# A change to a kernel

A Trainium2 kernel in Tile. Each change is traced through the code before it is run; then its result is given, and at the end why.

## The inputs

From the reference program:

~~~python
D_MODEL = 1024
BATCH = 1
SEQ = 256
DEPTH = 2
HG_HEADS = 4
HG_DK = 128
HG_DV = 128
HG_WIDTH = HG_HEADS * HG_DV
HG_CHUNK = 64
DA_HEADS = 4
DA_HEAD_DIM = 64
DA_V_DIM = 2 * DA_HEAD_DIM
DA_WIDTH = DA_HEADS * DA_V_DIM
Q_BLOCK = 128
D_FF = 2816
N_EXPERTS = 8
TOP_K = 2
D_FF_EXPERT = 3584
N_DENSE = (DEPTH + 1) // 2
N_MOE = DEPTH // 2
ADA_CHUNKS = 6
EPS = 1e-6
IN_SIZES = (HG_HEADS * HG_DK, HG_HEADS * HG_DK, HG_WIDTH, HG_WIDTH,
            DA_HEADS * 2 * DA_HEAD_DIM, DA_HEADS * 2 * DA_HEAD_DIM, DA_WIDTH,
            D_MODEL, D_MODEL)
D_IN = sum(IN_SIZES)
kernel_name = "hybrid_hgrn2_diffattn_moe_adaln"
_drawn_inputs = setup_inputs
def setup_inputs(seed: int = 0) -> dict:
    key = jax.random.key(seed)
    ks = jax.random.split(key, 24)
    f32 = jnp.float32
    D = D_MODEL
    def nrm(k, shape, scale):
        return jax.random.normal(k, shape, f32) * scale
    def gain(k, shape):
        return 1.0 + 0.05 * jax.random.normal(k, shape, f32)
    return {
        "x": nrm(ks[0], (BATCH, SEQ, D), 1.0),
        "c": nrm(ks[1], (BATCH, D), 1.0),
        "ada_w": nrm(ks[2], (DEPTH, D, ADA_CHUNKS * D), 0.5 * D ** -0.5),
        "ada_b": nrm(ks[3], (DEPTH, ADA_CHUNKS * D), 0.02),
        "norm_mix_g": gain(ks[4], (DEPTH, D)),
        "norm_ffn_g": gain(ks[5], (DEPTH, D)),
        "w_in": nrm(ks[6], (DEPTH, D, D_IN), D ** -0.5),
        "hgrn_lb_logits": nrm(ks[7], (DEPTH, HG_HEADS * HG_DK), 0.5),
        "hgrn_norm_g": gain(ks[8], (DEPTH, HG_DV)),
        "da_qnorm_g": gain(ks[9], (DEPTH, DA_HEAD_DIM)),
        "da_knorm_g": gain(ks[10], (DEPTH, DA_HEAD_DIM)),
        "da_lambda": nrm(ks[11], (DEPTH, 4, DA_HEAD_DIM), 0.1),
        "da_subln_g": gain(ks[12], (DEPTH, DA_V_DIM)),
        "w_branch_a": nrm(ks[13], (DEPTH, HG_WIDTH, D), HG_WIDTH ** -0.5),
        "w_branch_b": nrm(ks[14], (DEPTH, DA_WIDTH, D), DA_WIDTH ** -0.5),
        "w_out": nrm(ks[15], (DEPTH, D, D), D ** -0.5),
        "ffn_w1": nrm(ks[16], (N_DENSE, D, D_FF), D ** -0.5),
        "ffn_w3": nrm(ks[17], (N_DENSE, D, D_FF), D ** -0.5),
        "ffn_w2": nrm(ks[18], (N_DENSE, D_FF, D), D_FF ** -0.5),
        "moe_router": nrm(ks[19], (N_MOE, D, N_EXPERTS), D ** -0.5),
        "moe_w1": nrm(ks[20], (N_MOE, N_EXPERTS, D, D_FF_EXPERT), D ** -0.5),
        "moe_w3": nrm(ks[21], (N_MOE, N_EXPERTS, D, D_FF_EXPERT), D ** -0.5),
        "moe_w2": nrm(ks[22], (N_MOE, N_EXPERTS, D_FF_EXPERT, D), D_FF_EXPERT ** -0.5),
    }
def setup_inputs(seed=0):
    import zlib
    import numpy as np
    out = dict(_drawn_inputs(seed))
    spreads = {}
    factors = {'hgrn_norm_g': 4.492,
     'da_qnorm_g': 5.262,
     'da_knorm_g': 4.406,
     'da_lambda': 2.669,
     'da_subln_g': 4.607}
    for name, (base, spread) in spreads.items():
        noise = np.random.default_rng([zlib.crc32(name.encode()), seed]).standard_normal(out[name].shape)
        drawn = base * np.exp(spread * noise) if base else spread * noise
        out[name] = __import__('jax').numpy.asarray(drawn.astype(out[name].dtype))
    for name, factor in factors.items():
        out[name] = (out[name] * factor).astype(out[name].dtype)
    return out
~~~

## The kernel

This version passes the check below. Parts that the changes do not touch are left out, as marked.

~~~python
import math
from contextlib import ExitStack, contextmanager, nullcontext
import concourse.bass as bass
import concourse.tile as tile
from concourse import mybir
from concourse._compat import with_exitstack
F32 = mybir.dt.float32
F32R = mybir.dt.float32r
U8 = mybir.dt.uint8
U32 = mybir.dt.uint32
I32 = mybir.dt.int32
AF = mybir.ActivationFunctionType
ALU = mybir.AluOpType
AX = mybir.AxisListType
P = 128
D = 1024
S = 256
NT = S // P
KD = D // P
DEPTH = 2
HEADS = 4
HD = 64
DFF = 2816
DFE = 3584
NE = 8
EPS = 1e-6
LEVELS = (1, 2, 4, 8, 16, 32, 64)
# ... lines 28 to 34 stand in the diff
ORDER = ("rfsiqktgvao3b012", "rfgqktsvai2ob103")
ADA = {(0, 0): "tttttttt", (0, 1): "vvvvtvvv", (0, 2): "vvvtvvvv", (1, 0): "vvvvvvvv", (1, 1): "vvvvvvvv", (1, 2): "vtvvvvvv"}
QUEUES = (((0, 1), (0, 2)), ((1, 0), (1, 1)), ((1, 2),), ())
RATES = (1, 3, 3, 1)
DELAYS = (2, 8, 4, 0)
SLOTS = {"mix": {"r": 7, "a": 6}, "ffn": {"r": 12}}
@with_exitstack
def hybrid_trunk(ctx: ExitStack, tc: tile.TileContext, x, c, ada_w, ada_b, norm_mix_g, norm_ffn_g, w_in, lb_logits,
                 hgrn_norm_g, qnorm_g, knorm_g, da_lambda, subln_g, w_branch_a, w_branch_b, w_out, ffn_w1, ffn_w3,
                 ffn_w2, moe_router, moe_w1, moe_w3, moe_w2, k_ident, k_alibi, k_levels, k_upper, k_iota,
                 out, upto=99):
    nc = tc.nc
    v_, s_, g_, t_ = nc.vector, nc.scalar, nc.gpsimd, nc.tensor
    PSUM = bass.MemoryType.PSUM
    const = ctx.enter_context(tc.tile_pool(name="const", bufs=1))
    keep = ctx.enter_context(tc.tile_pool(name="keep", bufs=2))
    hp = ctx.enter_context(tc.tile_pool(name="hp", bufs=4))
    gp = ctx.enter_context(tc.tile_pool(name="gp", bufs=4))
    rawp = ctx.enter_context(tc.tile_pool(name="rawp", bufs=RAW_BUFS))
    splp = ctx.enter_context(tc.tile_pool(name="splp", bufs=SPLIT_BUFS))
# ... lines 55 to 61 left out
    def nm(s):
        uid[0] += 1
        return f"{s}_{uid[0]}"
    def w4(name, dt=F32, tag="r"):
        if tag == "h":
            return hp.tile([P, 1024], dt, tag="h", name=nm(name))
        if tag == "g":
            return gp.tile([P, 4 * (S + 2)], dt, tag="g", name=nm(name))[:, :1024]
        return phase[0].tile([P, 1024], dt, tag=tag, name=nm(name), bufs=SLOTS[phase[1]][tag])
    turn_mm = [0]
    def mm():
        turn_mm[0] += 1
        if turn_mm[0] % 3 == 0 and turn_mm[0] > 0:
            return adp.tile([P, 512], F32, tag="mm3", name=nm("mm"))
        return mmp.tile([P, 512], F32, tag="mm", name=nm("mm"))
    def ms():
        return msp.tile([P, 512], F32, tag="ms", name=nm("ms"))
    phase = [None, None]
    def at():
        return atp.tile([P, 512], F32, tag="at", name=nm("at"))
    def small(shape, name, dt=F32, bufs=None, pool=None):
        return (pool or phase[0]).tile(shape, dt, tag=name, name=nm(name), **({"bufs": bufs} if bufs else {}))
    @contextmanager
    def new_phase(name):
        with tc.tile_pool(name=nm(name), bufs=2) as pool:
            phase[:] = [pool, name]
            yield
# ... lines 89 to 91 left out
    def load(src, raw=None, **dims):
        if raw is None:
            raw = rawp.tile([P, 2048], F32, tag="raw", name=nm("raw"))
        if dims:
            n = src.shape[1] * src.shape[2]
            ins = nc.sync.dma_start(raw[:, :n].rearrange("p (k f) -> p k f", **dims), src)
            first_load.append(ins.ins)
        else:
            nc.sync.dma_start(raw, src)
        return raw
# ... lines 102 to 105 left out
    def split(r):
        dims = list(r.shape[1:])
        n = 1
        for d in dims:
            n *= d
        wh = splp.tile([P, 1024], F32R, tag="wh", name=nm("wh"))[:, :n]
        wl = splp.tile([P, 1024], F32R, tag="wl", name=nm("wl"))[:, :n]
        if len(dims) == 2:
            wh, wl = (q.rearrange("p (a b) -> p a b", a=dims[0]) for q in (wh, wl))
        for op, pieces in zip("ad", PIECES[phase[1]]):
            for i in range(pieces):
                c = slice(i * r.shape[1] // pieces, (i + 1) * r.shape[1] // pieces)
                if op == "a":
                    s_.activation(wh[:, c], r[:, c], AF.Copy)
                else:
                    v_.tensor_tensor(wl[:, c], r[:, c], wh[:, c].bitcast(F32), op=ALU.subtract)
        return wh, wl
    def cols_src(w, k0, c0, nk, ncols):
        return w[k0 * P:(k0 + nk) * P, c0:c0 + ncols].rearrange("(k p) f -> p k f", p=P)
    def three(ps, xh, xl, wh, wl, first, last, x_is_moving):
        for i, (a, b) in enumerate(((xh, wh), (xh, wl), (xl, wh))):
            lhs, rhs = (b, a) if x_is_moving else (a, b)
            t_.matmul(ps, lhsT=lhs, rhs=rhs, start=first and i == 0, stop=last and i == 2)
    xT = [const.tile([P, 4, S], F32, name=f"xT{h}") for h in range(2)]
    ident = const.tile([P, P], F32, name="ident")
# ... lines 131 to 143 left out
    for r0, src in ((R_QN, qnorm_g), (R_KN, knorm_g)):
        for half in range(2):
# ... lines 146 to 156 left out
    def ada_steps(l, r):
        got = {}
        wv = ada_w[l].rearrange("(p k) f -> k p f", k=KD)[:, :, r * 2048:(r + 1) * 2048]
        bias = bcol[:, l * 48 + r * 16:l * 48 + r * 16 + 16].rearrange("p (q j) -> p q j", j=4)
        halves = 2 if (l, r) == (0, 0) else 1
        w = 512 // halves
        def step(k):
            if k == 0:
                got["ps"] = [adp.tile([P, 512], F32, tag="ada", name=nm("ada"))] + [at() for _ in range(halves - 1)]
# ... lines 166 to 169 left out
            if k == KD - 1 and halves == 2:
                raw = rawp.tile([P, 2048], F32, tag="raw", name=nm("raw"))
# ... lines 172 to 174 left out
            else:
                raw = load(wv[k])
# ... lines 177 to 186 left out
            for h, acc in enumerate(got["ps"]):
# ... lines 188 to 190 left out
                if k == KD - 1:
                    row, ps = got["row"], ms()
                    v_.tensor_copy(row[:, h * w:(h + 1) * w], acc[:, :w])
                    js = range(h * 4 // halves, (h + 1) * 4 // halves)
                    for i, j in enumerate(js):
                        t_.transpose(ps[:, i * P:(i + 1) * P], row[:, j * P:(j + 1) * P], ident)
                    js = slice(js[0], js[-1] + 1)
# ... lines 198 to 233 left out
    def norm_T(rb, gain, sc, sh, xr=None):
        gm = small([P, KD], "gm", pool=keep)
        hs, ls = ([w4(n, F32R, "h").rearrange("p (k t) -> p k t", k=4) for _ in range(2)] for n in ("hh", "hl"))
        for part in ((0, 1), (2, 3)) if xr else ((0, 1, 2, 3),):
            js = slice(part[0], part[-1] + 1)
            gv, scv, av = (q.rearrange("p (h i) -> p h i", i=4)[:, :, js] for q in (gm, sc, gain))
            v_.scalar_tensor_tensor(gv, scv, 1.0, av, op0=ALU.add, op1=ALU.mult)
            for k in [4 * h + i for h in range(2) for i in part]:
                h, i = k // 4, k % 4
                hi, lo = hs[h], ls[h]
# ... lines 244 to 255 left out
    def proj_T(w, c0, xh, xl, nk, evac, ncols, order=None):
        cw, n_ = 512 if nk == 4 else 256, xh[0].shape[2]
        for b0 in range(0, ncols, cw):
            ps = {}
            for k0 in range(0, nk, 8):
                kn = min(8, nk - k0)
                raw = load(cols_src(w, k0, c0 + b0, kn, cw), k=kn)[:, :kn * cw].rearrange("p (k f) -> p k f", k=kn)
                fill()
                uw = cw // 2
                for u in range(2):
                    wh, wl = split(raw[:, :, u * uw:(u + 1) * uw])
                    for g in range(uw // P):
# ... lines 268 to 270 left out
                        for n, k in enumerate(order or range(kn)):
                            kk = k0 + k
# ... lines 273 to 276 left out
    def proj_N(w, c0, xh, xl, evac):
        ps = [mm() for _ in range(NT)]
        for k0 in range(0, KD, 4):
            raw = load(cols_src(w, k0, c0, 4, 512), k=4)
            fill()
            for h in range(2):
                wh, wl = split(raw[:, h * 1024:(h + 1) * 1024])
                for t in range(NT):
                    tok = slice(t * P, (t + 1) * P)
                    for k in range(2):
                        kk = k0 + 2 * h + k
# ... lines 288 to 337 left out
    v_.tensor_tensor(lmx, lb0, lb1, op=ALU.max)
# ... lines 339 to 357 left out
        hi = heads(w4("oh", F32R, tag))
        lo = heads(w4("ol", F32R, tag))
# ... lines 360 to 377 left out
    def mixer(l, norm, early, rb):
# ... lines 379 to 384 left out
        def parts(early_too=False):
# ... lines 386 to 448 left out
        def scores():
# ... lines 450 to 459 left out
            used = 0
            for li, H in enumerate(LEVELS):
# ... lines 462 to 464 left out
                first, second = pairs(kq, H)[:, :, 0, :], pairs(q, H)[:, :, 1, :]
# ... lines 466 to 502 left out
        def attention(bq):
# ... lines 504 to 507 left out
            nk = (bq + 1) * P
            po = ms()
            for hp in range(HEADS // 2):
                pr = small([P, 2, 2, S], "pr")
                for cc in range(2):
                    ps = at().rearrange("p (h s) -> p h s", h=2)[:, :, :nk]
                    rows_ = slice(cc * HD, (cc + 1) * HD)
# ... lines 515 to 529 left out
                for i in range(2):
# ... lines 531 to 534 left out
                    pt = at()
# ... lines 536 to 557 left out
        yh, yl = [], []
        for i in range(2):
            a, bb = gates[0][i], gates[1][i]
            hi, lo = heads(w4("yh", F32R, "h")), heads(w4("yl", F32R, "h"))
# ... lines 562 to 573 left out
    def unnormed(gain, sc, sh):
        gm = small([P, KD], "gmu", pool=keep, bufs=1)
        v_.scalar_tensor_tensor(gm, sc, 1.0, gain, op0=ALU.add, op1=ALU.mult)
        hs, ls = ([gp.tile([P, 4 * (S + 2)], F32R, tag="g", name=nm(n)).rearrange("p (k t) -> p k t", k=4) for _ in range(2)]
                  for n in ("xh", "xl"))
        for h in range(2):
            hi, lo, b = hs[h][:, :, S:], ls[h][:, :, S:], sh[:, 4 * h:4 * h + 4].unsqueeze(2).broadcast_to((P, 4, 2))
            s_.activation(hi, b, AF.Copy)
            v_.tensor_tensor(lo, b, hi.bitcast(F32), op=ALU.subtract)
        def then(g, xk):
            hi, lo = (q[g // 4][:, g % 4, :S] for q in (hs, ls))
# ... lines 585 to 600 left out
    def dense_ffn(early, rb, norm, l):
        scaled = scaler(rb)
        hh, hl = [], []
        for g0 in range(0, DFF // P, 2):
# ... lines 605 to 610 left out
            sa = small([P, 2, S], "sa")
            hi, lo = (q[-1][:, g0 % 4:g0 % 4 + 2, :] for q in (hh, hl))
            def ev_s(g, ps, sa=sa):
                z, b = scaled(ps)
                s_.activation(sa[:, g, :], z, AF.Silu, bias=b)
            proj_T(ffn_w1[0], g0 * P, xh, xl, KD, ev_s, 256)
            def ev_u(g, ps, sa=sa, hi=hi, lo=lo):
                if ps.shape[1] > S:
                    z, b = scaled(ps)
                    v_.scalar_tensor_tensor(sa[:, g, :], z, b, sa[:, g, :], op0=ALU.add, op1=ALU.mult)
                else:
                    v_.tensor_tensor(sa[:, g, :], sa[:, g, :], ps, op=ALU.mult)
                s_.activation(hi[:, g, :], sa[:, g, :], AF.Copy)
                v_.tensor_tensor(lo[:, g, :], sa[:, g, :], hi[:, g, :].bitcast(F32), op=ALU.subtract)
            proj_T(ffn_w3[0], g0 * P, xh, xl, KD, ev_u, 256)
# ... lines 626 to 632 left out
    def natural(t, j, ps):
        for k in range(4):
            t_.transpose(ps[:, k * P:(k + 1) * P], xT[j][:, k, t * P:(t + 1) * P], ident)
    def store(xs):
        for t in range(NT):
            nc.sync.dma_start(out[0, t * P:(t + 1) * P, :], xs[t])
    def moe(y, l, pdp):
        gain, sc, sh = pcol[:, R_FFN + 8 * l:R_FFN + 8 * l + 8], ada[l, 2]["col"][:, 0:8], ada[l, 1]["col"][:, 8:16]
        gm = small([P, KD], "gm", pool=keep)
        v_.scalar_tensor_tensor(gm, sc, 1.0, gain, op0=ALU.add, op1=ALU.mult)
        rg = small([P, KD, NE], "rg", bufs=1)
        v_.tensor_tensor(rg, router, gm.unsqueeze(2).broadcast_to((P, KD, NE)), op=ALU.mult)
        rsh = small([P, KD, NE], "rsh", bufs=1)
        v_.tensor_tensor(rsh, router, sh.unsqueeze(2).broadcast_to((P, KD, NE)), op=ALU.mult)
        rsum = small([P, NE], "rsum", bufs=1)
        v_.tensor_reduce(rsum, rsh.rearrange("p k e -> p e k"), axis=AX.X, op=ALU.add)
        ps = at()
        t_.matmul(ps[:, :NE], lhsT=ones, rhs=rsum, start=True, stop=True)
        rc = small([P, NE], "rc", bufs=1)
        v_.tensor_copy(rc, ps[:, :NE])
        row = small([P, 512], "sa")
        nc.sync.dma_start(row, ada_b[l, 4096:].rearrange("(q f) -> q f", q=4).unsqueeze(1).broadcast_to((4, 32, 512)))
        v_.tensor_tensor(row, row, ada[l, 2]["row"], op=ALU.add)
        grow = small([P, 512], "sa")[:2 * 32, :]
        nc.sync.dma_start(grow, norm_ffn_g[l].rearrange("(q f) -> q f", q=2).unsqueeze(1).broadcast_to((2, 32, 512)))
        v_.scalar_tensor_tensor(grow, row[:2 * 32, :], 1.0, grow, op0=ALU.add, op1=ALU.mult)
        gmb = to_bcast(grow, 0, w4("gmb", tag="g"))
        g2b = to_bcast(row, 2, small([P, D], "g2b", bufs=1))
        lp = [ms() for _ in range(NT)]
        xs = [small([P, D], "xs") for _ in range(NT)]
        xg = [small([P, D], "xg") for _ in range(NT)]
        def turn(j):
            fs = slice(j * 512, (j + 1) * 512)
            for t in range(NT):
                ps = mm() if j else at()
                natural(t, j, ps)
                s_.activation(xs[t][:, fs], ps, AF.Copy)
                v_.tensor_tensor(xg[t][:, fs], ps, gmb[:, fs], op=ALU.mult)
        acc, ev_x = residual_T(lambda: ada[l, 1]["col"][:, 0:8])
        def ev_r(g, ps):
            ev_x(g, ps)
            for t in range(NT):
                t_.matmul(lp[t][:, :NE], lhsT=xT[g // 4][:, g % 4, t * P:(t + 1) * P], rhs=rg[:, g, :],
                          start=g == 0, stop=g == KD - 1)
            if g == 3:
                turn(0)
        proj_T(w_out[l], 0, y[0], y[1], KD, ev_r, D)
        if SW == 0:
            turn(1)
        r = rows_rstd(acc, lp[0][:, NE:NE + NT])
        if SW == 1:
            turn(1)
        lg = small([P, NT, NE], "lg", bufs=1)
        m8 = small([P, NT, NE], "m8", bufs=1)
        i8 = small([P, NT, NE], "i8", U32, bufs=1)
        for t in range(NT):
            v_.scalar_tensor_tensor(lg[:, t, :], lp[t][:, :NE], r[:, t:t + 1], rc, op0=ALU.mult, op1=ALU.add)
            v_.max(m8[:, t, :], lg[:, t, :])
            v_.max_index(i8[:, t, :], m8[:, t, :], lg[:, t, :])
        if SW == 2:
            turn(1)
        fi = small([P, NT, 2], "fi", bufs=1)
        v_.tensor_scalar(fi, i8[:, :, 0:2], 1.0, None, op0=ALU.add)
        oh = small([P, NT * 2, NE], "oh", bufs=1)
        v_.tensor_tensor(oh, iota[:, :NE].unsqueeze(1).broadcast_to((P, NT * 2, NE)),
                         fi.rearrange("p t i -> p (t i)").unsqueeze(2).broadcast_to((P, NT * 2, NE)), op=ALU.is_equal)
        ohv = oh.rearrange("p (t i) e -> p t i e", i=2)
        mask = small([P, NT, NE], "mask", bufs=1)
        v_.tensor_tensor(mask, ohv[:, :, 0, :], ohv[:, :, 1, :], op=ALU.add)
        ps, count = at(), mm()
        maskv = mask.rearrange("p t e -> p (t e)")
        t_.matmul(ps[:, 0:16], lhsT=upper, rhs=maskv, start=True, stop=False)
        t_.matmul(ps[:, 8:16], lhsT=ones, rhs=mask[:, 0, :], start=False, stop=True)
        t_.matmul(count[:, :16], lhsT=ones, rhs=maskv, start=True, stop=True)
        if SW == 3:
            turn(1)
        posm = small([P, NT, NE], "posm", bufs=1)
# ... lines 710 to 718 stand in the diff
        s_.activation(dl, dl, AF.Exp)
        v_.tensor_scalar(wt[:, :, 0:1], dl, 1.0, None, op0=ALU.add)
        v_.reciprocal(wt[:, :, 0:1], wt[:, :, 0:1])
        v_.tensor_tensor(wt[:, :, 1:2], wt[:, :, 0:1], dl, op=ALU.mult)
        v_.tensor_tensor(oh, oh, wt.rearrange("p t i -> p (t i)").unsqueeze(2).broadcast_to((P, NT * 2, NE)), op=ALU.mult)
        comb = small([P, NT, NE], "comb", bufs=1)
# ... lines 725 to 936 stand in the diff
    def late_constants():
        nc.sync.dma_start(upper, k_upper)
        nc.sync.dma_start(iota, k_iota)
        nc.sync.dma_start(router, moe_router[0].rearrange("(k p) e -> p k e", p=P))
    lams = []
    def lambdas():
        lamv = w4("lamv")
        nc.sync.dma_start(lamv[:, :DEPTH * 4 * HD], da_lambda.rearrange("l f d -> (l f d)").partition_broadcast(P))
        lprod = w4("lprod")[:, :2 * DEPTH * HD].rearrange("p (n d) -> p n d", d=HD)
        lv = lamv[:, :DEPTH * 4 * HD].rearrange("p (n b d) -> p n b d", b=2, d=HD)
        v_.tensor_tensor(lprod, lv[:, :, 0, :], lv[:, :, 1, :], op=ALU.mult)
        lsum = const.tile([P, 2 * DEPTH], F32, name="lsum")
        v_.tensor_reduce(lsum, lprod, axis=AX.X, op=ALU.add)
        lexp = const.tile([P, 2 * DEPTH], F32, name="lexp")
        s_.activation(lexp, lsum, AF.Exp)
        for l in range(DEPTH):
            lam = const.tile([P, 1], F32, name=f"lam{l}")
            v_.tensor_tensor(lam, lexp[:, 2 * l:2 * l + 1], lexp[:, 2 * l + 1:2 * l + 2], op=ALU.subtract)
            v_.tensor_scalar(lam, lam, 0.8 - 0.6 * math.exp(-0.3 * l), None, op0=ALU.add)
            lams.append(lam)
# ... lines 957 to 960 left out
    for l in range(DEPTH):
        if upto <= 2 * l:
            break
        if l == 0:
            fillers.append(lambdas)
# ... lines 966 to 975 left out
        def end_of_mixer(then=None):
            acc, ev_x = residual_T(lambda: ada[l, 1]["col"][:, 0:8], then)
            proj_T(w_out[l], 0, y[0], y[1], KD, ev_x, D)
# ... lines 979 to 982 left out
        if l % 2 == 0:
            with new_phase("ffn"):
                gain = pcol[:, R_FFN + 8 * l:R_FFN + 8 * l + 8]
                sc, sh = ada[l, 2]["col"][:, 0:8], ada[l, 1]["col"][:, 8:16]
                early, then = unnormed(gain, sc, sh)
                acc = end_of_mixer(then)
                queue(*QUEUES[2 * l + 1])
                if l == 0:
                    fillers.append(late_constants)
                filling[:] = -DELAYS[2 * l + 1], RATES[2 * l + 1]
                rb = in_sbuf(norm_rows(acc))
                acc, early = dense_ffn(early, rb, lambda: norm_T(rb, gain, sc, sh), l)
                while fillers:
                    fillers.pop(0)()
        else:
            before_experts.close()
            turn_mm[0] = -(1 << 30)
            with tc.tile_pool(name="pdp", bufs=2, space=PSUM) as pdp, new_phase("moe"):
                moe(y, l, pdp)
    if upto < 4:
        before_experts.close()
        with new_phase("moe"):
            xs = []
            for t in range(NT):
                xs.append(small([P, D], "xs"))
                for j in range(2):
                    ps = at()
                    natural(t, j, ps)
                    s_.activation(xs[t][:, j * 512:(j + 1) * 512], ps, AF.Copy)
            store(xs)
_INS = ["x", "c", "ada_w", "ada_b", "norm_mix_g", "norm_ffn_g", "w_in", "hgrn_lb_logits", "hgrn_norm_g", "da_qnorm_g",
        "da_knorm_g", "da_lambda", "da_subln_g", "w_branch_a", "w_branch_b", "w_out", "ffn_w1", "ffn_w3", "ffn_w2",
        "moe_router", "moe_w1", "moe_w3", "moe_w2"]
_OUTS = [((1, S, D), "float32")]
def _constants():
# ... lines 1018 to 1020 left out
    dist = (i[:, None] + P - np.arange(S)[None, :]).astype(np.float32)
    alibi = np.where(dist[:, None, :] >= 0, -slopes[None, :, None] * dist[:, None, :], np.float32(-1e30))
    s, t = i[:, None], i[None, :]
    levels = np.stack([((t > s) & ((s ^ t) >= h) & ((s ^ t) < 2 * h)).reshape(P, -1, 2, h)[:, :, 1, :].reshape(P, HD)
                       for h in LEVELS], axis=1)
# ... lines 1026 to 1032 left out
def kernel(**inputs):
# ... lines 1034 to 1039 left out
    for name, a in given:
        a = _np.ascontiguousarray(a)
        arrays[f"in_{name}_dram"] = a
        args.append(nc.dram_tensor(f"in_{name}_dram", a.shape, mybir.dt.from_np(a.dtype), kind="ExternalInput").ap())
    for i, (shape, dtype) in enumerate(_OUTS):
        args.append(nc.dram_tensor(f"out_{i}_dram", shape, mybir.dt.from_np(_np.dtype(dtype)), kind="ExternalOutput").ap())
# ... lines 1046 to 1049 left out
~~~

## The check

Each version is built for the chip and then run in the instruction-level simulator with its race detector on. The run must end, and the outputs must be finite and agree with the reference within bounds. A version can fail by a data race, a semaphore race, a deadlock, NaN or inf, wrong values, a read of memory that it has not written, or a refusal by the build. The simulator fills memory that was never written with NaN and refuses most reads of bytes that still belong to an earlier tile. Tile gives a tile its slot at its first write; tiles of one tag take their slots in the order in which the code first writes them, while other ready work may be reordered; a deadlock over slots is found when the kernel is built.

## Change 1, to the kernel above

~~~diff
--- before.py
+++ after.py
@@ -28,7 +28,10 @@
 C_HQ, C_HF, C_HI, C_HG, C_DQ, C_DK, C_DV, C_GA, C_GB = 0, 512, 1024, 1536, 2048, 2560, 3072, 3584, 4608
 R_MIX, R_FFN, R_LB, R_QN, R_KN, R_SUB, R_HN, R_ALL = 0, 16, 32, 40, 42, 44, 46, 48
 RAW_BUFS, RAW_MORE, SPLIT_BUFS, MM_BUFS, MS_BUFS = 6, 6, 4, 2, 2
-OV_AT = 3
+OV_AT = (1, 0)
+CAP, CAP_LOW, NBIG = 96, 64, 3
+CAPS = (96, 64, 96, 64, 96, 64, 96, 64)
+RANK = (None, 3, 0, 4, 1, 5, 2, 6)
 EARLY = 3
 SW = 3
 PIECES = {"mix": (1, 1), "ffn": (1, 1), "moe": (1, 1)}
@@ -710,9 +713,6 @@
         v_.scalar_tensor_tensor(posm.rearrange("p t e -> p (t e)"), ps[:, :16], 1.0, maskv, op0=ALU.add, op1=ALU.mult)
         cnt = small([P, NE], "cnt", bufs=1)
         v_.tensor_reduce(cnt, count[:, :16].rearrange("p (t e) -> p e t", t=NT), axis=AX.X, op=ALU.add)
-        v_.tensor_reduce(cnt[:, 0:1], cnt, axis=AX.X, op=ALU.max)
-        cnti = small([P, 1], "cnti", I32, bufs=1)
-        v_.tensor_copy(cnti, cnt[:, 0:1])
         wt = small([P, NT, 2], "wt", bufs=1)
         dl = small([P, NT, 1], "dl", bufs=1)
         v_.tensor_tensor(dl, m8[:, :, 1:2], m8[:, :, 0:1], op=ALU.subtract)
@@ -725,212 +725,292 @@
         v_.tensor_tensor(comb, ohv[:, :, 0, :], ohv[:, :, 1, :], op=ALU.add)
         def own():
             return small([P, S], "sqk", pool=keep).rearrange("p (t s) -> p t s", t=NT)
-        def slots(e, pos, weight, pm=None):
+        def slots(pos, weight, n=P, pm=None):
             pm = small([P, NT, P], "pm") if pm is None else pm
             for t in range(NT):
-                w = weight[:, t:t + 1] if weight is r else weight[:, t, e:e + 1]
-                v_.tensor_scalar(pm[:, t, :], iota, pos[:, t, e:e + 1], w, op0=ALU.is_equal, op1=ALU.mult)
+                v_.tensor_scalar(pm[:, t, :n], iota[:, :n], pos[:, t:t + 1], weight[:, t:t + 1], op0=ALU.is_equal, op1=ALU.mult)
             return pm
-        def pick(ps, j, pm):
+        def pick(ps, j, pm, n):
             for k in range(4):
                 kk = j * 4 + k
                 for t in range(NT):
-                    t_.matmul(ps[:, k * P:(k + 1) * P], lhsT=xg[t][:, kk * P:(kk + 1) * P], rhs=pm[:, t, :],
+                    t_.matmul(ps[:, k * n:(k + 1) * n], lhsT=xg[t][:, kk * P:(kk + 1) * P], rhs=pm[:, t, :n],
                               start=t == 0, stop=t == NT - 1)
-        def way_back(e, pos, own=lambda: None):
-            pm, pt = slots(e, pos, comb, own()), own()
+        def gather(p):
+            n = CAPS[p]
+            pm = slots(pos_of[p], r, n)
+            xp = gp.tile([P, KD * CAP], F32, tag="g", name=nm("X"))[:, :KD * n].rearrange("p (k n) -> p k n", n=n)
+            for j in range(2):
+                ps = ms()[:, :4 * n]
+                pick(ps, j, pm, n)
+                js = slice(j * 4, j * 4 + 4)
+                v_.tensor_tensor(xp[:, js, :], ps.rearrange("p (k n) -> p k n", n=n),
+                                 sh[:, js].unsqueeze(2).broadcast_to((P, 4, n)), op=ALU.add)
+            return xp
+        first_x = None
+        pos_of, comb_of, ids = [posm[:, :, 0]], [comb[:, :, 0]], [None]
+        first_x = gather(0)
+        NR = NE - 1
+        key = small([P, NE], "key", bufs=1)
+        v_.scalar_tensor_tensor(key, cnt, 8.0, iota[:, :NE], op0=ALU.mult, op1=ALU.subtract)
+        gt = small([P, NR, NR], "gt", bufs=1)
+        v_.tensor_tensor(gt, key[:, 1:].unsqueeze(1).broadcast_to((P, NR, NR)), key[:, 1:].unsqueeze(2).broadcast_to((P, NR, NR)),
+                         op=ALU.is_gt)
+        rank = small([P, NR], "rank", bufs=1)
+        v_.tensor_reduce(rank, gt, axis=AX.X, op=ALU.add)
+        v_.tensor_scalar(rank, rank, 1.0, None, op0=ALU.add)
+        sel = small([P, NR, NR], "sel", bufs=1)
+        v_.tensor_tensor(sel, iota[:, :NR].unsqueeze(2).broadcast_to((P, NR, NR)), rank.unsqueeze(1).broadcast_to((P, NR, NR)),
+                         op=ALU.is_equal)
+        by = small([P, NR, NR], "by", bufs=1)
+        def ranked(src, name):
+            n = src.shape[1]
+            dst = small([P, n, NR], name, bufs=1)
+            for i in range(n):
+                v_.tensor_tensor(by, sel, src[:, i, 1:].unsqueeze(1).broadcast_to((P, NR, NR)), op=ALU.mult)
+                v_.tensor_reduce(dst[:, i, :], by, axis=AX.X, op=ALU.add)
+            return dst
+        number = ranked(iota[:, :NE].unsqueeze(1), "number")
+        idi = small([P, NR], "idi", I32, bufs=1)
+        v_.tensor_scalar(idi, number[:, 0, :], -1.0, None, op0=ALU.add)
+        posr = ranked(posm, "posr")
+        combr = ranked(comb, "combr")
+        for p in range(1, NE):
+            pos_of.append(posr[:, :, RANK[p]])
+            comb_of.append(combr[:, :, RANK[p]])
+        cap = small([P, NE], "cap", bufs=1)
+        v_.memset(cap[:, 0:1], float(CAPS[0]))
+        v_.tensor_scalar(cap[:, 1:], rank, NBIG + 0.5, float(CAP - CAP_LOW), op0=ALU.is_lt, op1=ALU.mult)
+        v_.tensor_scalar(cap[:, 1:], cap[:, 1:], float(CAP_LOW), None, op0=ALU.add)
+        over = small([P, NE], "over", bufs=1)
+        v_.tensor_tensor(over, cnt, cap, op=ALU.subtract)
+        most = small([P, 1], "most", bufs=1)
+        v_.tensor_reduce(most, over, axis=AX.X, op=ALU.max)
+        cnti = small([P, 1], "cnti", I32, bufs=1)
+        v_.tensor_scalar(cnti, most, float(S), None, op0=ALU.add)
+        ups = [mm(), mm(), at()]
+        dns = [pdp.tile([P, 512], F32, tag="pd", name=nm("pd")) for _ in range(2)]
+        def overflow():
+            pos2 = small([P, NT, NE], "pos2", bufs=1)
+            v_.tensor_tensor(pos2, posm, cap.unsqueeze(1).broadcast_to((P, NT, NE)), op=ALU.subtract)
+            for turn_ in range(2):
+                for e in range(NE):
+                    overflow_of(e, pos2)
+                v_.tensor_scalar(pos2, pos2, -128.0, None, op0=ALU.add)
+        def overflow_of(e, pos2):
+            pm = slots(pos2[:, :, e], r, P, own())
+            xo = [small([P, 512], "row", pool=keep, bufs=1)] + [small([P, S], "sumsq", pool=keep) for _ in range(2)]
+            xo = [q[:, i:i + P] for q in xo for i in range(0, q.shape[1], P)]
+            for j in range(2):
+                ps = ms()
+                pick(ps, j, pm, P)
+                for k in range(4):
+                    kk = j * 4 + k
+                    s_.activation(xo[kk], ps[:, k * P:(k + 1) * P], AF.Identity, bias=sh[:, kk:kk + 1])
+            pm, pt = slots(pos2[:, :, e], comb[:, :, e], P, own()), own()
             ps = ms()
             for t in range(NT):
                 t_.transpose(ps[:, t * P:(t + 1) * P], pm[:, t, :], ident)
-            pt = small([P, NT, P], "pt", bufs=1) if pt is None else pt
             s_.activation(pt.rearrange("p t s -> p (t s)"), ps[:, :S], AF.Copy)
-            return pt
-        def way_parted(e):
-            pt = way_back(e, posm)
-            weight = small([P, 1], "weight", bufs=1)
-            v_.tensor_reduce(weight, pt.rearrange("p t s -> p (t s)"), axis=AX.X, op=ALU.add)
-            one = small([P, NT, P], "one", F32R, bufs=1)
-            v_.tensor_scalar(one, pt, 0.0, None, op0=ALU.not_equal)
-            return one, weight
-        def overflow():
-            pos2 = small([P, NT, NE], "pos2", bufs=1)
-            v_.tensor_scalar(pos2, posm, -128.0, None, op0=ALU.add)
-            for e in range(NE):
-                pm = slots(e, pos2, r, own())
-                xo = [small([P, 512], "row", pool=keep, bufs=1)] + [small([P, S], "sumsq", pool=keep) for _ in range(2)]
-                xo = [q[:, i:i + P] for q in xo for i in range(0, q.shape[1], P)]
-                for j in range(2):
+            pab, pd = ups[:2], dns
+            for ch in range(DFE // 512):
+                for wm, pa in zip((moe_w1, moe_w3), pab):
+                    for k in range(KD):
+                        rw = small([P, 512], "sa")
+                        nc.sync.dma_start(rw, wm[0, e, k * P:(k + 1) * P, ch * 512:(ch + 1) * 512])
+                        t_.matmul(pa, lhsT=xo[k], rhs=rw, start=k == 0, stop=k == KD - 1)
+                sa = small([P, 512], "sa")
+                s_.activation(sa, pab[0], AF.Silu)
+                v_.tensor_tensor(sa, sa, pab[1], op=ALU.mult)
+                ps = ms()
+                for k in range(4):
+                    t_.transpose(ps[:, k * P:(k + 1) * P], sa[:, k * P:(k + 1) * P], ident)
+                uT = small([P, 512], "sa")
+                s_.activation(uT, ps, AF.Copy)
+                for k in range(4):
+                    kk = ch * 4 + k
+                    for h in range(2):
+                        rw = small([P, 512], "sa")
+                        nc.sync.dma_start(rw, moe_w2[0, e, kk * P:(kk + 1) * P, h * 512:(h + 1) * 512])
+                        t_.matmul(pd[h], lhsT=uT[:, k * P:(k + 1) * P], rhs=rw, start=kk == 0, stop=kk == DFE // P - 1)
+            for h in range(2):
+                fs = slice(h * 512, (h + 1) * 512)
+                sa = small([P, 512], "sa")
+                v_.tensor_tensor(sa, pd[h], g2b[:, fs], op=ALU.mult)
+                for t in range(NT):
                     ps = ms()
-                    pick(ps, j, pm)
-                    for k in range(4):
-                        kk = j * 4 + k
-                        s_.activation(xo[kk], ps[:, k * P:(k + 1) * P], AF.Identity, bias=sh[:, kk:kk + 1])
-                pt = way_back(e, pos2, own)
-                pd = [at() for _ in range(2)]
-                for ch in range(DFE // 512):
-                    pab = [mm() for _ in range(2)]
-                    for wm, pa in zip((moe_w1, moe_w3), pab):
-                        for k in range(KD):
-                            rw = small([P, 512], "sa")
-                            nc.sync.dma_start(rw, wm[0, e, k * P:(k + 1) * P, ch * 512:(ch + 1) * 512])
-                            t_.matmul(pa, lhsT=xo[k], rhs=rw, start=k == 0, stop=k == KD - 1)
-                    sa = small([P, 512], "sa")
-                    s_.activation(sa, pab[0], AF.Silu)
-                    v_.tensor_tensor(sa, sa, pab[1], op=ALU.mult)
-                    ps = ms()
-                    for k in range(4):
-                        t_.transpose(ps[:, k * P:(k + 1) * P], sa[:, k * P:(k + 1) * P], ident)
-                    uT = small([P, 512], "sa")
-                    s_.activation(uT, ps, AF.Copy)
-                    for k in range(4):
-                        kk = ch * 4 + k
-                        for h in range(2):
-                            rw = small([P, 512], "sa")
-                            nc.sync.dma_start(rw, moe_w2[0, e, kk * P:(kk + 1) * P, h * 512:(h + 1) * 512])
-                            t_.matmul(pd[h], lhsT=uT[:, k * P:(k + 1) * P], rhs=rw, start=kk == 0, stop=kk == DFE // P - 1)
+                    t_.matmul(ps, lhsT=pt[:, t, :], rhs=sa, start=True, stop=True)
+                    v_.tensor_tensor(xs[t][:, fs], xs[t][:, fs], ps, op=ALU.add)
+        units = [(p, i) for p in range(NE) for i in range(4)]
+        def half_of(i):
+            return 512 if i < 3 else 256
+        def up_srcs(p, i):
+            n, c0 = half_of(i), i * 1024
+            nk = 1024 // n
+            for k0 in range(0, KD, nk):
+                for wm in (moe_w1, moe_w3):
+                    yield lambda wm=wm, k0=k0: wm[0, which(p)].rearrange("o (k p) f -> p (o k) f", p=P)[:, k0:k0 + nk, c0:c0 + 2 * n]
+        def down_srcs(p, i):
+            n = half_of(i)
+            rows_ = n // P
+            for k0 in range(0, rows_, 2):
                 for h in range(2):
-                    fs = slice(h * 512, (h + 1) * 512)
-                    sa = small([P, 512], "sa")
-                    v_.tensor_tensor(sa, pd[h], g2b[:, fs], op=ALU.mult)
-                    for t in range(NT):
-                        ps = ms()
-                        t_.matmul(ps, lhsT=pt[:, t, :], rhs=sa, start=True, stop=True)
-                        v_.tensor_tensor(xs[t][:, fs], xs[t][:, fs], ps, op=ALU.add)
-        units = [(e, ch) for e in range(NE) for ch in range(DFE // 512)]
+                    c = i * 1024 // n + h
+                    yield lambda c=c, k0=k0: moe_w2[0, which(p)].rearrange("o (c p k) f -> p (o c) k f", p=P, k=rows_)[:, c, k0:k0 + 2, :]
+        def which(p):
+            if p == 0:
+                return slice(0, 1)
+            if ids[p] is None:
+                ids[p] = nc.values_load(idi[0:1, RANK[p]:RANK[p] + 1], engines=(mybir.EngineType.SP,), min_val=1, max_val=NE - 1)
+            return bass.ds(ids[p], 1)
+        ids += [None] * NR
         plan = []
-        def down_src(e, ch, k0):
-            return moe_w2[0, e, (ch * 4 + k0) * P:(ch * 4 + k0 + 2) * P, :].rearrange("(k p) f -> p k f", p=P), 2
-        for n, (e, ch) in enumerate(units):
-            plan += [(cols_src(wm[0, e], k0, ch * 512, 4, 512), 4) for wm in (moe_w1, moe_w3) for k0 in (0, 4)]
+        for n, unit in enumerate(units):
+            plan += up_srcs(*unit)
             if n:
-                plan += [down_src(*units[n - 1], k0) for k0 in (0, 2)]
-        e, ch = units[-1]
-        plan += [(cols_src(moe_w2[0, e], ch * 4, 0, 4, 512), 4), ([cols_src(moe_w2[0, e], ch * 4, c, 4, 256) for c in (512, 768)], 4)]
+                plan += down_srcs(*units[n - 1])
+        plan += down_srcs(*units[-1])
         loaded = []
-        slots_ = RAW_BUFS + RAW_MORE + 1
+        slots_ = RAW_BUFS + RAW_MORE + 1 + SPLIT_BUFS
         def ahead(n):
             while len(loaded) < min(n, len(plan)):
-                (src, k), turn_ = plan[len(loaded)], len(loaded) % slots_
-                if turn_ == slots_ - 1:
-                    raw, halves = None, [xt.rearrange("p k t -> p (k t)") for xt in xT]
+                src, turn_ = plan[len(loaded)](), len(loaded) % slots_
+                k = src.shape[1]
+                if turn_ >= RAW_BUFS + RAW_MORE:
+                    if turn_ == RAW_BUFS + RAW_MORE:
+                        halves = [xt.rearrange("p k t -> p (k t)") for xt in xT]
+                    else:
+                        halves = [splp.tile([P, 1024], F32, tag=tag, name=nm("raw")) for tag in ("wh", "wl")]
+                    for h, half in enumerate(halves):
+                        nc.sync.dma_start(half.rearrange("p (k f) -> p k f", k=k // 2), src[:, h * k // 2:(h + 1) * k // 2, :])
                 else:
                     tag = {"pool": phase[0], "tag": "raw2", "bufs": RAW_MORE} if turn_ >= RAW_BUFS else {"pool": rawp, "tag": "raw"}
                     raw = tag.pop("pool").tile([P, 2048], F32, name=nm("raw"), **tag)
                     halves = [raw[:, h * 1024:(h + 1) * 1024] for h in range(2)]
-                if raw is None and not isinstance(src, list):
-                    k //= 2
-                    src = [src[:, h * k:(h + 1) * k, :] for h in range(2)]
-                if isinstance(src, list):
-                    for half, part in zip(halves, src):
-                        nc.sync.dma_start(half.rearrange("p (k f) -> p k f", k=k), part)
-                else:
                     load(src, raw, k=k)
                 loaded.append(halves)
         used = [0]
-        def next_halves():
+        def next_tile():
             ahead(used[0] + 1)
             used[0] += 1
-            return [split(half) for half in loaded[used[0] - 1]]
+            return loaded[used[0] - 1]
         ahead(slots_)
-        def gather(e):
-            pm = slots(e, posm, r)
-            hi, lo = (w4("g", F32R, "g") for _ in range(2))
-            for j in range(2):
-                ps = at()
-                pick(ps, j, pm)
-                for k in range(4):
-                    kk = j * 4 + k
-                    ks, src = slice(kk * P, (kk + 1) * P), ps[:, k * P:(k + 1) * P]
-                    s_.activation(hi[:, ks], src, AF.Identity, bias=sh[:, kk:kk + 1])
-                    v_.scalar_tensor_tensor(lo[:, ks], src, sh[:, kk:kk + 1], hi[:, ks].bitcast(F32),
-                                            op0=ALU.add, op1=ALU.subtract)
-            return hi, lo
-        def up(gh, gl):
-            pab = []
-            for _ in range(2):
-                pa = mm()
-                for k0 in (0, 4):
-                    for h, (wh, wl) in enumerate(next_halves()):
-                        for k in range(2):
-                            kk = k0 + 2 * h + k
-                            ks, fs = slice(kk * P, (kk + 1) * P), slice(k * 512, (k + 1) * 512)
-                            three(pa, gh[:, ks], gl[:, ks], wh[:, fs], wl[:, fs], kk == 0, kk == KD - 1, False)
-                pab.append(pa)
+        def up(p, i, xp):
+            n, rows_, big = half_of(i), half_of(i) // P, CAPS[p] > 64
+            nk = 1024 // n
+            for k0 in range(0, KD, nk):
+                tiles = [next_tile() for _ in range(2)]
+                for k in range(k0, k0 + nk):
+                    at_ = (k - k0) * 2 * n
+                    rhs = [[tiles[m][at_ // 1024][:, at_ % 1024 + h * n:at_ % 1024 + (h + 1) * n] for h in range(2)] for m in range(2)]
+                    for m in range(2):
+                        for h in range(2):
+                            for s in range(2):
+                                q = 32 * (2 * h + s)
+                                t_.matmul(ups[m][q:q + 32, :n], lhsT=xp[:, k, 32 * s:32 * s + 32], rhs=rhs[m][h], start=k == 0, stop=k == KD - 1)
+                    if big:
+                        for m in range(2):
+                            for h in range(2):
+                                q = 32 * (2 * m + h)
+                                t_.matmul(ups[2][q:q + 32, :n], lhsT=xp[:, k, 64:96], rhs=rhs[m][h], start=k == 0, stop=k == KD - 1)
             sa = small([P, 512], "sa")
-            s_.activation(sa, pab[0], AF.Silu)
-            v_.tensor_tensor(sa, sa, pab[1], op=ALU.mult)
-            ps = ms()
-            for k in range(4):
-                t_.transpose(ps[:, k * P:(k + 1) * P], sa[:, k * P:(k + 1) * P], ident)
-            u = w4("u", F32R, "h")
-            s_.activation(u[:, :512], ps, AF.Copy)
-            v_.tensor_tensor(u[:, 512:], ps, u[:, :512].bitcast(F32), op=ALU.subtract)
-            return u
-        def down(ch, u, pd):
-            for k0 in (0, 2):
-                for k, (wh, wl) in enumerate(next_halves()):
-                    add_rows(ch, u, k0 + k, [(ps, wh[:, fs], wl[:, fs]) for ps, fs in pd])
-        def add_rows(ch, u, k, parts):
-            us, ul = (slice(o + k * P, o + (k + 1) * P) for o in (0, 512))
-            for ps, wh, wl in parts:
-                three(ps, u[:, us], u[:, ul], wh, wl, ch == 0 and k == 0, ch == DFE // 512 - 1 and k == 3, False)
-        def scatter(way, ps, fs, last, parted=True):
-            n = fs.stop - fs.start
+            s_.activation(sa[:, :n], ups[0][:, :n], AF.Silu)
+            v_.tensor_tensor(sa[:, :n], sa[:, :n], ups[1][:, :n], op=ALU.mult)
+            parts = [(sa, 0, P)]
+            if big:
+                sb = small([P, 512], "sa")
+                s_.activation(sb[64:, :n], ups[2][:64, :n], AF.Silu)
+                v_.tensor_tensor(sb[64:, :n], sb[64:, :n], ups[2][64:, :n], op=ALU.mult)
+                parts.append((sb, 64, 64))
+            def turned():
+                u = w4("u", tag="h")
+                us = []
+                for i_, (q, p0, m) in enumerate(parts):
+                    ps = ms()[:, :rows_ * m]
+                    for k in range(rows_):
+                        t_.transpose(ps[:, k * m:(k + 1) * m], q[p0:, :n].rearrange("s (p k) -> s k p", k=rows_)[:, k, :], ident[p0:, p0:])
+                    dst = u[:, 512 * i_:512 * i_ + rows_ * m]
+                    (v_.tensor_copy(dst, ps) if i_ else s_.activation(dst, ps, AF.Copy))
+                    us.append(dst.rearrange("p (k m) -> p k m", m=m))
+                return us
+            return turned
+        def down(p, i, us):
+            rows_ = half_of(i) // P
+            for k0 in range(0, rows_, 2):
+                tiles = [next_tile() for _ in range(2)]
+                for k in range(k0, k0 + 2):
+                    first, last = i == 0 and k == 0, i == 3 and k == rows_ - 1
+                    rhs = [[tiles[h][k - k0][:, c * 512:(c + 1) * 512] for c in range(2)] for h in range(2)]
+                    for h in range(2):
+                        for c in range(2):
+                            for s in range(2):
+                                q = 32 * (2 * c + s)
+                                t_.matmul(dns[0][q:q + 32, :], lhsT=us[0][:, k, 64 * h + 32 * s:64 * h + 32 * s + 32], rhs=rhs[h][c],
+                                          start=first and h == 0, stop=last and h == 1)
+                    if len(us) > 1:
+                        for c in range(2):
+                            for h in range(2):
+                                q = 32 * (2 * c + h)
+                                t_.matmul(dns[1][q:q + 32, :], lhsT=us[1][:, k, 32 * h:32 * h + 32], rhs=rhs[h][c], start=first, stop=last)
+        def way_back(p):
+            nb = 2 if CAPS[p] > 64 else 1
+            ps = ms()[:, :nb * S]
+            for b in range(nb):
+                pm = small([P, NT, P], "pm")
+                io = iota[:, 64 * b:64 * b + (32 if b else 64)]
+                n = io.shape[1]
+                for t in range(NT):
+                    v_.tensor_scalar(pm[:, t, :].rearrange("p (d n) -> p d n", n=n), io.unsqueeze(1).broadcast_to((P, P // n, n)),
+                                     pos_of[p][:, t:t + 1], comb_of[p][:, t:t + 1], op0=ALU.is_equal, op1=ALU.mult)
+                    t_.transpose(ps[:, b * S + t * P:b * S + (t + 1) * P], pm[:, t, :], ident)
+            weight = small([P, 2], "weight")
+            v_.tensor_reduce(weight[:, :nb], ps.rearrange("p (b t) -> p b t", b=nb), axis=AX.X, op=ALU.add)
+            one = w4("one", F32R, "g")[:, :2 * S].rearrange("p (b t s) -> p b t s", b=2, t=NT)
+            v_.tensor_scalar(one[:, :nb].rearrange("p b t s -> p (b t s)"), ps, 0.0, None, op0=ALU.not_equal)
+            return one, weight
+        def finish(p, way):
             one, weight = way
-            ya = small([P, 512], "sa")[:, :n]
-            v_.scalar_tensor_tensor(ya, ps, weight, g2b[:, fs], op0=ALU.mult, op1=ALU.mult)
-            if parted:
+            ys, ya2 = [], w4("ya", tag="g")
+            for b in range(2 if CAPS[p] > 64 else 1):
+                ya = ya2[:, b * 512:(b + 1) * 512]
+                for c in range(2):
+                    cs_ = slice(64 * c, 64 * c + 64)
+                    v_.scalar_tensor_tensor(ya[cs_], dns[b][cs_], weight[cs_, b:b + 1], g2b[cs_, c * 512:(c + 1) * 512], op0=ALU.mult, op1=ALU.mult)
                 y = w4("y", F32R, "h")
-                yh, yl = y[:, :n], y[:, 512:512 + n]
-                s_.activation(yh, ya, AF.Copy)
-                v_.tensor_tensor(yl, ya, yh.bitcast(F32), op=ALU.subtract)
+                s_.activation(y[:, :512], ya, AF.Copy)
+                v_.tensor_tensor(y[:, 512:], ya, y[:, :512].bitcast(F32), op=ALU.subtract)
+                ys += [(b, y[:, :512]), (b, y[:, 512:])]
             for t in range(NT):
-                ps = ms()[:, :n]
-                if parted:
-                    t_.matmul(ps, lhsT=one[:, t, :], rhs=yh, start=True, stop=False)
-                    t_.matmul(ps, lhsT=one[:, t, :], rhs=yl, start=False, stop=True)
-                else:
-                    t_.matmul(ps, lhsT=one[:, t, :].bitcast(F32), rhs=ya, start=True, stop=True)
-                v_.tensor_tensor(xs[t][:, fs], xs[t][:, fs], ps, op=ALU.add)
-                if last:
-                    nc.sync.dma_start(out[0, t * P:(t + 1) * P, fs], xs[t][:, fs])
-        def finish(e, ch, u, pd):
-            if (e, ch) != units[-1]:
-                down(ch, u, pd)
-                if ch == DFE // 512 - 1:
-                    for ps, fs in pd:
-                        scatter(way[0], ps, fs, False)
-                return
-            for k0, (wh, wl) in zip((0, 2), next_halves()):
-                for k in range(2):
-                    ws = slice(k * 512, (k + 1) * 512)
-                    add_rows(ch, u, k0 + k, [(pd[0][0], wh[:, ws], wl[:, ws])])
-            scatter(way[0], *pd[0], True)
-            for part, (wh, wl) in zip(pd[1:], next_halves()):
-                for k in range(4):
-                    ws = slice(k * 256, (k + 1) * 256)
-                    add_rows(ch, u, k, [(part[0], wh[:, ws], wl[:, ws])])
-                scatter(way[0], *part, True, part is not pd[-1])
-        parts, before, way = gather(0), None, [None]
-        for n, (e, ch) in enumerate(units):
-            if ch == 0:
-                here = parts
-                pd = [(pdp.tile([P, 512], F32, tag="pd", name=nm("pd")), slice(c, c + 512)) for c in (0, 512)]
-                if e == NE - 1:
-                    pd[1:] = [(ps[:, :256], slice(c, c + 256)) for ps, c in ((pd[1][0], 512), (at(), 768))]
-            u = up(*here)
+                ps = [ms() for _ in range(2)]
+                for n, (b, y) in enumerate(ys):
+                    for c in range(2):
+                        cs_ = slice(64 * c, 64 * c + 64)
+                        t_.matmul(ps[c], lhsT=one[cs_, b, t, :], rhs=y[cs_, :], start=n == 0, stop=n == len(ys) - 1)
+                for c in range(2):
+                    fs = slice(c * 512, (c + 1) * 512)
+                    v_.tensor_tensor(xs[t][:, fs], xs[t][:, fs], ps[c], op=ALU.add)
+                    if p == NE - 1:
+                        nc.sync.dma_start(out[0, t * P:(t + 1) * P, fs], xs[t][:, fs])
+        here, before, way = first_x, None, {}
+        for n, (p, i) in enumerate(units):
+            turned = up(p, i, here)
             if before:
-                finish(*before)
-            before = (e, ch, u, pd)
-            if n == OV_AT:
-                flag = nc.values_load(cnti[0:1, 0:1], min_val=0, max_val=S)
-                with tc.If(flag > P):
+                down(*before)
+                if before[1] == 3:
+                    finish(before[0], way[before[0]])
+            before = (p, i, turned())
+            if (p, i) == OV_AT:
+                flag = nc.values_load(cnti[0:1, 0:1], min_val=0, max_val=2 * S)
+                with tc.If(flag > S):
                     overflow()
-            if ch == 2:
-                way[0] = way_parted(e)
-            if ch == 4 and e + 1 < NE:
-                parts = gather(e + 1)
-        finish(*before)
+            if i == 1:
+                way[p] = way_back(p)
+            if i == 2 and p + 1 < NE:
+                here_next = gather(p + 1)
+            if i == 3 and p + 1 < NE:
+                here = here_next
+        down(*before)
+        finish(before[0], way[before[0]])
     upper = const.tile([P, P], F32, name="upper")
     iota = const.tile([P, P], F32, name="iota")
     router = const.tile([P, KD, NE], F32, name="router")
~~~

### Trace

1. Hunks.
- Constants: `OV_AT = (1, 0)`, `CAPS`, `RANK`, `NBIG`.
- `cnti` moves later, and `cnt[:, 0]` keeps its count.
- `slots`, `pick` and `gather` take a width n; `xp` is fp32 in tag "g".
- New rank tiles `key`, `gt`, `rank`, `sel`, `idi`, `posr`, `combr`, `cap`.
- Long-lived PSUM tiles `ups` (mm, mm, at) and `dns` (pd, pd).
- `overflow` runs two turns in `ups[:2]` and `dns`.
- Weight plan with register-indexed experts, 17 slots including "wh"/"wl".
- `up` and `down` become 32-column fp32 matmuls; `way_back`, `finish` and the loop are new.

2. Ranking. Is `iota` 1-based? The unchanged code compares it with `fi = i8 + 1`, so column e holds e+1, and `posm` is also 1-based. `key = 8*cnt - iota` differs per expert because the offsets span less than 8. `gt[i,j]` is key_j > key_i, so `rank` is a permutation of 1..7 and `sel[r,e]` is one-hot. `number` holds 2..8 and `idi` holds 1..7, within `min_val=1, max_val=7`. Positions p = 2, 4, 6 have `RANK` 0, 1, 2 and `CAPS` 96, which agrees with `rank < 3.5` giving 32 + 64. `cnti = most + 256` lies between 160 and 448, inside 0..512.

3. Plan against consumption. Units with i < 3 have n = 512 and nk = 2: eight up tiles of [2, 1024], four down tiles. For i = 3, n = 256 and nk = 4: four up tiles of [4, 512] at columns 3072..3583, two down tiles. `up` takes tiles in (k0, w1, w3) order and `down` in (k0, h) order, as yielded. The loop runs up(n) then down(n-1), as the plan does. For i = 3, k = 3: `at_ = 1536`, half 1, columns 512..1023, inside the half. `ahead(17)` covers 8 + 8 + 1 entries, all for expert 0, so no `idi` load is needed yet. `ids` grows to eight entries before `which(1)`.

4. Slot reuse of weights. Turns 0–5 use raw (6), turns 6–11 raw2 (6), turn 12 `xT`, turns 13–16 wh/wl (4 each). Is `xT` overwritten while still needed? Entry 12 is written after `turn(1)` and the router matmuls in code. Entry 29 is emitted by `next_tile` long after the matmuls reading entry 12. Both are tracked write-after-read edges on the same tile. `split` is no longer called in this phase, so wh/wl have no competitor.

5. Row mapping of w2. For `rows_ = 4`, `(c p k)` gives row c·512 + 4p + k with c = 2i + h, reaching 5 of 7 chunks' indices 0..6. For `rows_ = 2`, 14 chunks exist and c = 12, 13 starts at row 3072. The transpose reads `"s (p k) -> s k p"`, so partition p of block k is hidden column p·rows_ + k of half h. The two sides match.

6. Accumulation bits. Four groups are open in each bank of `ups`. Does one `start` clear another? The Trainium skill's "PSUM — Partial Sum Buffer" states that the cleared region is the bank on the quadrants written, and that groups in different quadrants are independent. Each output is `[q:q + 32]` with q in 0, 32, 64, 96 and one group per q. In `dns[0]`, q depends on (c, s); `start=first and h == 0` fires once per quadrant and h = 1 adds. In `dns[1]`, q = 32(2c + h) starts once at i = 0, k = 0. For a 96-slot expert, `pick` opens its groups one after another in a 384-column span. All of these use 128 rows, so only column tiles share a bank.

7. Partition 96 and shifted operands. The Trainium skill's "TensorE: Matmul & The Clock Gate" lists 0/32/64/96 as tile positions, taken from the output's start partition, which admits q = 96. `s_.activation(sb[64:, :n], ups[2][:64, :n], ...)` reads from partition 0 and writes from 64; whether ScalarE restricts that shift, the Trainium skill does not say, so it stays open. The following multiply has one PSUM input, and both inputs start at 64. The transpose of `sb[64:]` uses `ident[64:, 64:]` and gets its own `ms()` tile.

8. Way back. Block 0 repeats slots 1..64 twice across 128 columns, so partition 64c + s carries slot s + 1, as in `dns[0]`. Block 1 repeats slots 65..96 four times, matching `dns[1]` partition 64c + 32h + s. The matmul over `one[cs_, 1, t, :]` therefore sums both h partials. Row tiles 0 and 64 write `ps[0]` and `ps[1]`, two live tiles in separate banks. For small experts only block 0 of `one`, `weight` and `dns` is read, and it is written. Empty slots hold `sh` in `xp`, a finite value, and get weight 0. `weight[cs_]` and `g2b[cs_]` start on the same partition.

9. Slot counts. Tag "sa" (2): `sa` and `sb` live until `turned()`, and `down` and `finish` in between take none, since `ya2` sits in "g". Tag "g" (4): at (p, 0) `xp_p`, `one_{p-1}`, `ya2`; at (p, 2) `xp_p`, `one_p`, `xp_{p+1}`; three at most, with `gmb` finished at `turn(1)`. `xp` is 3072 bytes against a slot of 4128. Tag "h" (4): one `u` and two `y`, then the next `u`. Tag "ms" (2): `finish` and `turned` hold two each, and each pair is freed by its own readers. Tag "mm" (2): `count` is read by the `cnt` reduce before `ups` is first written. No `at()` follows `ups[2]`; the pool's size is in lines left out. No cycle forms.

10. The conditional. With a mean count of 64, the fourth-ranked expert can exceed 64, so the branch may run. Does it destroy open sums? At (1, 0) the code has already emitted `up(1,0)`, `down(0,3)`, `finish(0)` and `turned()`. `ups[:2]` and `dns` are fully consumed. The next `up(1,1)` and `down(1,0)` restart with `start` true. `pos2 = posm - cap` gives 1..128 in the first turn and the rest after subtracting 128; unrouted tokens are negative and match nothing. `own()` is called three times against two slots, and the first tile is freed after `pick`. Fifty weight tiles are loaded and all used at that point, so nothing prefetched is pending. `ids[1]` is loaded before the block on the sync engine, which issues every DMA that uses it.

11. Output. `xs[t][:, fs]` is stored only in `finish(7)`, after all adds, for both t and both c. The fp32 matmuls replace the split form, as `pick` already does.

12. Weighing. No fault follows from the printed lines. What remains is a possible refusal at build: the shifted activation, the output at partition 96, or the register-indexed rearranged sources. The riskiest new access is four open groups per bank, closed by `q = 32 * (2 * c + s)` together with `start=first and h == 0`. The version is expected to pass.

Verdict before the run: it passes the check (chance of passing: 64 in 100).

### Result

The version passed the check. It also gave the right result on a Trainium2 chip.

## Why change 1 passed

A near version deadlocked:

~~~text
DeadlockException: Deadlock detected!
Tile pm_4664_19322 (needed by I-19323, InstTensorScalarPtr from kernel.py::731) is waiting for a slot of tag 'pm' of pool 'moe_1085' (bufs=2); all of that tag's slots are held by pm_4643_19119, pm_4644_19124.
Tile sa_4613_18888 (needed by I-18889, InstTensorScalarPtr from kernel.py::978) is waiting for a slot of tag 'sa' of pool 'moe_1085' (bufs=2); all of that tag's slots are held by sa_4609_18862, sa_4610_18865.
Tile raw_4670_19350 (needed by I-19352, InstDMACopy from kernel.py::885) is waiting for a slot of tag 'wh' of pool 'splp' (bufs=4); all of that tag's slots are held by raw_4633_19045, raw_4635_19049, raw_4659_19281, raw_4668_19346.
[cut]
~~~

From that version to this one:

~~~diff
--- before.py
+++ after.py
@@ -971,7 +971,7 @@
         def finish(p, way):
             one, weight = way
-            ys = []
+            ys, ya2 = [], w4("ya", tag="g")
             for b in range(2 if CAPS[p] > 64 else 1):
-                ya = small([P, 512], "sa")
+                ya = ya2[:, b * 512:(b + 1) * 512]
                 for c in range(2):
                     cs_ = slice(64 * c, 64 * c + 64)
~~~

The tightest place is tag "sa", with two slots (`bufs=2` in the message). For a 96-slot expert `up` takes both, `sa` and `sb`, and only the transposes in `turned()` free them. The loop calls `finish(before[0], ...)` before `turned()`.

In the near version `finish` took `ya = small([P, 512], "sa")`, a third tile. The deciding rule is the check's: tiles of one tag are first written in code order. The transposes of `turned()` write `ms()` tiles that come after the `ms()` tiles of `finish`. Those need `y`, `y` needs `ya`, and `ya` needs a slot that only the transposes release.

The message shows the wait: `sa_4613_18888` needs a slot held by `sa_4609_18862` and `sa_4610_18865`, likely `ya` behind `sa` and `sb`. The message names no unit. It is likely (2, 0), the first unit where a big `up` precedes a `finish`; at (1, 0) one slot stays free. The waits on 'pm' and 'wh' likely queue behind this cycle.

`ya2 = w4("ya", tag="g")` removes the cycle. Tag "g" has four slots and at that point holds `xp`, the previous `one` and `ya2`, which is three. The chip run gave the right result too.

The trace in hindsight. Step 9 decided it: `finish` takes no "sa" slot while `sa` and `sb` live, and "g" holds three of four.

Step 4 is false at "`split` is no longer called in this phase": `moe` calls `proj_T(w_out[l], ...)`, which calls `split`. Those wh/wl tiles are freed by that projection's matmuls, before the expert loads in code, so the conclusion stands.

The build and the chip run settle the three open doubts: the partition-shifted activation, the output at partition 96 and the register-indexed sources. No run shows whether `overflow` was entered.

Step 2 inferred a 1-based `iota` without its constant, and step 9's `at` pool size lay in left-out lines.

To carry over. When a change defers the readers of some tiles past another routine, as `turned()` is deferred past `finish`, count that tag's live tiles at every allocation in between against its `bufs`, for the case that holds the most.
